# adaLN modulation and gate recomputed as VectorE dot products against a broadcast SiLU(c), with the gate row passed through a DRAM scratch tile

A Trainium2 kernel in Tile, reviewed for correctness before it was run.

## The reference

~~~python
import jax, jax.numpy as jnp
from jax import lax
import numpy as np
D_MODEL = 4096
BATCH = 1
SEQ = 256
DEPTH = 1
HEAD_DIM = 128
D_MIX = D_MODEL
W_A = D_MIX // 2
W_B = D_MIX - W_A
N_GROUPS_A = W_A // HEAD_DIM
N_GROUPS_B = W_B // HEAD_DIM
CONV_A = 3
CONV_B = 31
D_IN = 4 * W_A + 3 * W_B
SPLITS = (W_A, 2 * W_A, 3 * W_A, 4 * W_A, 4 * W_A + W_B, 4 * W_A + 2 * W_B)
EPS = 1e-6
kernel_name = "hymba_style_conv_hybrid_adaln"
def _rmsnorm(x, g):
    xf = x.astype(jnp.float32)
    y = xf * lax.rsqrt(jnp.mean(xf * xf, axis=-1, keepdims=True) + EPS)
    return (y * g.astype(jnp.float32)).astype(x.dtype)
def _layernorm(x, g, b):
    xf = x.astype(jnp.float32)
    mu = jnp.mean(xf, axis=-1, keepdims=True)
    xc = xf - mu
    var = jnp.mean(xc * xc, axis=-1, keepdims=True)
    y = xc * lax.rsqrt(var + EPS) * g.astype(jnp.float32) + b.astype(jnp.float32)
    return y.astype(x.dtype)
def _causal_depthwise_conv(u, w):
    k, ch = w.shape
    return lax.conv_general_dilated(
        u, w[:, None, :].astype(u.dtype),
        window_strides=(1,), padding=((k - 1, 0),),
        dimension_numbers=("NWC", "WIO", "NWC"),
        feature_group_count=ch)
def setup_inputs(seed: int = 0) -> dict:
    key = jax.random.key(seed)
    ks = jax.random.split(key, 14)
    f32 = jnp.float32
    x = jax.random.normal(ks[0], (BATCH, SEQ, D_MODEL), f32)
    c = jax.random.normal(ks[1], (BATCH, D_MODEL), f32)
    norm_g = 1.0 + 0.01 * jax.random.normal(ks[2], (DEPTH, D_MODEL), f32)
    w_ada = 0.5 * D_MODEL ** -0.5 * jax.random.normal(ks[3], (DEPTH, D_MODEL, 3 * D_MODEL), f32)
    b_ada = 0.01 * jax.random.normal(ks[4], (DEPTH, 3 * D_MODEL), f32)
    w_in = D_MODEL ** -0.5 * jax.random.normal(ks[5], (DEPTH, D_MODEL, D_IN), f32)
    conv_a_w = CONV_A ** -0.5 * jax.random.normal(ks[6], (DEPTH, CONV_A, W_A), f32)
    conv_b_w = CONV_B ** -0.5 * jax.random.normal(ks[7], (DEPTH, CONV_B, W_B), f32)
    conv_b_b = 0.01 * jax.random.normal(ks[8], (DEPTH, W_B), f32)
    ln_b_g = 1.0 + 0.01 * jax.random.normal(ks[9], (DEPTH, W_B), f32)
    ln_b_b = 0.01 * jax.random.normal(ks[10], (DEPTH, W_B), f32)
    w_out = D_MIX ** -0.5 * jax.random.normal(ks[11], (DEPTH, D_MIX, D_MODEL), f32)
    final_g = 1.0 + 0.01 * jax.random.normal(ks[12], (D_MODEL,), f32)
    return {"x": x, "c": c, "norm_g": norm_g, "w_ada": w_ada, "b_ada": b_ada,
            "w_in": w_in, "conv_a_w": conv_a_w, "conv_b_w": conv_b_w,
            "conv_b_b": conv_b_b, "ln_b_g": ln_b_g, "ln_b_b": ln_b_b,
            "w_out": w_out, "final_g": final_g}
def reference(x, c, norm_g, w_ada, b_ada, w_in, conv_a_w, conv_b_w, conv_b_b,
              ln_b_g, ln_b_b, w_out, final_g):
    c_act = jax.nn.silu(c)
    for l in range(DEPTH):
        mod = c_act @ w_ada[l] + b_ada[l]
        shift, scale, gate = jnp.split(mod, 3, axis=-1)
        h = _rmsnorm(x, norm_g[l]) * (1.0 + scale[:, None, :]) + shift[:, None, :]
        proj = jnp.einsum("bsd,de->bse", h, w_in[l])
        a_b, a_c, a_x, a_z, b_v, b_g, b_z = jnp.split(proj, SPLITS, axis=-1)
        y_a = a_b * _causal_depthwise_conv(a_c * a_x, conv_a_w[l]) * jax.nn.silu(a_z)
        u = b_v * jax.nn.sigmoid(b_g)
        u = _causal_depthwise_conv(u, conv_b_w[l]) + conv_b_b[l]
        y_b = jax.nn.silu(_layernorm(u, ln_b_g[l], ln_b_b[l])) * jax.nn.silu(b_z)
        y = jnp.concatenate([y_a, y_b], axis=-1)
        x = x + gate[:, None, :] * jnp.einsum("bse,ed->bsd", y, w_out[l])
    return _rmsnorm(x, final_g)
_first_inputs = setup_inputs
def setup_inputs(seed=0):
    import zlib
    import numpy as np
    out = dict(_first_inputs(seed))
    spreads = {}
    factors = {}
    for name, (base, spread) in spreads.items():
        noise = np.random.default_rng([zlib.crc32(name.encode()), seed]).standard_normal(out[name].shape)
        drawn = base * np.exp(spread * noise) if base else spread * noise
        out[name] = __import__('jax').numpy.asarray(drawn.astype(out[name].dtype))
    for name, factor in factors.items():
        out[name] = (out[name] * factor).astype(out[name].dtype)
    return out
_narrow_inputs = setup_inputs
def setup_inputs(seed=0):
    out = dict(_narrow_inputs(seed))
    wider = {'norm_g': 12.0,
     'b_ada': 7.54,
     'conv_b_b': 12.0,
     'ln_b_g': 12.0,
     'ln_b_b': 12.0,
     'final_g': 6.48}
    for name, times in wider.items():
        mean = out[name].mean()
        out[name] = (mean + times * (out[name] - mean)).astype(out[name].dtype)
    return out
_drawn_inputs = setup_inputs
def setup_inputs(seed=0):
    import zlib
    import numpy as np
    out = dict(_drawn_inputs(seed))
    spreads = {}
    factors = {'conv_b_b': 2.865, 'ln_b_g': 4.431, 'ln_b_b': 5.396}
    for name, (base, spread) in spreads.items():
        noise = np.random.default_rng([zlib.crc32(name.encode()), seed]).standard_normal(out[name].shape)
        drawn = base * np.exp(spread * noise) if base else spread * noise
        out[name] = __import__('jax').numpy.asarray(drawn.astype(out[name].dtype))
    for name, factor in factors.items():
        out[name] = (out[name] * factor).astype(out[name].dtype)
    return out
~~~

## The kernel before

This version passed the check below.

~~~python
from contextlib import ExitStack
import numpy as np
import concourse.bacc as bacc
import concourse.bass as bass
import concourse.tile as tile
from concourse import mybir
from concourse._compat import with_exitstack
from concourse.bass_utils import run_bass_kernel_spmd
from concourse.masks import make_identity
F32 = mybir.dt.float32
F32R = mybir.dt.float32r
AF = mybir.ActivationFunctionType
ALU = mybir.AluOpType
P = 128
D = 4096
S = 256
NS = S // P
KT = D // P
CT = 512
NE = 7 * 2048 // CT
NDT = D // CT
NB = 16
TAPS = 31
EPS = 1e-6
BLOCKS = (4, 4, 4, 6, 6, 8)
EARLY = {0: 12, 1: 10}
KD = 2
AHEAD = 1
LEAD = 2
KEEP = 3
HOLD = 5
GATE_PE = (0, 1)
GATE_RUN = {0: (0, 70), 1: (70, 115), 2: (115, 185), 3: (185, 231)}
A_SPAN = 5
CONV_END = 43
NORM_AT = 45
NORM_SPAN = 20
LOAD_AT = 1
TILE_SPAN = 4
O_BADA = 0
O_G = O_BADA + 64
O_CAW = O_G + 32
O_CBW = O_CAW + 48
O_CBB = O_CBW + NB * TAPS
O_LNG = O_CBB + NB
O_LNB = O_LNG + NB
PK = O_LNB + NB
def _segments():
    order = [16, 20, 17, 21, 18, 22, 19, 23]
    order += [e + i for i in range(4) for e in (4, 8, 0, 12)]
    order += [24, 25, 26, 27]
    segs, done = [], dict.fromkeys(order, 0)
    for b in range(len(BLOCKS)):
        for n, e in enumerate(order if (len(BLOCKS) - 1 - b) % 2 == 0 else order[::-1]):
            k0, k1 = done[e], sum(BLOCKS[:b + 1]) - (KD if n < EARLY.get(b, 0) else 0)
            done[e] = k1
            if n == 0 and b:
                segs[-1][0], segs[-1][3] = b, k1
            else:
                segs.append([b, e, k0, k1])
    return segs
SEGS = _segments()
FIRST_USE = {}
for _t, _k in enumerate(k for _, _, k0, k1 in SEGS for k in range(k0, k1, KD)):
    FIRST_USE.setdefault(_k, _t)
UNITS = [[0, KD]]
for _k in range(KD, KT, KD):
    if UNITS[1:] and UNITS[-1][1] == KD and FIRST_USE[_k] - FIRST_USE[_k - KD] < 4:
        UNITS[-1][1] += KD
    else:
        UNITS.append([_k, KD])
@with_exitstack
def decoder_block(ctx: ExitStack, tc: tile.TileContext, x, c, w_mod, w_gate, w_in, w_out, xt, pk, b_gate, final_g, out):
    nc = tc.nc
    const = ctx.enter_context(tc.tile_pool(name="const", bufs=1))
    big = ctx.enter_context(tc.tile_pool(name="big", bufs=33))
    ada = ctx.enter_context(tc.tile_pool(name="ada", bufs=1))
    raws = ctx.enter_context(tc.tile_pool(name="raws", bufs=10))
    split = ctx.enter_context(tc.tile_pool(name="split", bufs=3))
    pmm = ctx.enter_context(tc.tile_pool(name="pmm", bufs=3, space=bass.MemoryType.PSUM))
    pms = ctx.enter_context(tc.tile_pool(name="pms", bufs=2, space=bass.MemoryType.PSUM))
    def bigt(name, shape=(P, 2, 512), dtype=F32):
        return big.tile(list(shape), dtype, tag="a", name=name)
    def rawt(name, shape=(P, 2, 512)):
        return raws.tile(list(shape), F32, tag="r", name=name)
    def misc(name, shape=(P, 512)):
        return pms.tile(list(shape), F32, tag="m", name=name)
    ident = const.tile([P, P], F32, name="ident")
    make_identity(nc, ident)
    ones = const.tile([P, P], F32, name="ones")
    nc.gpsimd.memset(ones, 1.0)
    mean_w = const.tile([P, P], F32, name="mean_w")
    nc.gpsimd.memset(mean_w, 1.0 / (NB * P))
    cact = const.tile([P, KT], F32, name="cact")
    nc.sync.dma_start(cact, c[0].rearrange("(p j) -> p j", j=KT))
    nc.scalar.activation(out=cact, in_=cact, func=AF.Silu)
    pks = const.tile([P, PK], F32, name="pks")
    nc.scalar.dma_start(pks, pk)
    caw = pks[:, O_CAW:O_CAW + 48].rearrange("p (t k) -> p t k", k=3)
    cbw = pks[:, O_CBW:O_CBW + NB * TAPS].rearrange("p (t k) -> p t k", k=TAPS)
    xv = x[0].rearrange("(s p) d -> p s d", p=P)
    ov = out[0].rearrange("(s p) d -> p s d", p=P)
    def rsqrt(y, v, t):
        nc.scalar.activation(out=t, in_=v, func=AF.Sqrt)
        nc.vector.reciprocal(out=y, in_=t)
        nc.vector.tensor_tensor(out=t, in0=y, in1=y, op=ALU.mult)
        nc.vector.tensor_tensor(out=t, in0=t, in1=v, op=ALU.mult)
        nc.vector.tensor_scalar(out=t, in0=t, scalar1=-0.5, scalar2=1.5, op0=ALU.mult, op1=ALU.add)
        nc.vector.tensor_tensor(out=y, in0=y, in1=t, op=ALU.mult)
    def load_w(src, k0, name, keep=False):
        raw = rawt(f"{name}_r")
        nc.sync.dma_start(raw, src[k0 // KD])
        if keep:
            hi, lo = (bigt(f"{name}_{t}", (P, KD, CT), F32R) for t in "hl")
        else:
            hi, lo = (split.tile([P, KD, CT], F32R, tag=t, name=f"{name}_{t}") for t in "hl")
        nc.scalar.copy(hi, raw)
        nc.vector.tensor_tensor(out=lo, in0=raw, in1=hi.bitcast(F32), op=ALU.subtract)
        return hi, lo
    def products(ps, act, parts, k0, first, last, tokens=range(NS)):
        hi, lo = parts
        for i in range(KD):
            a = act[(k0 + i) // 2]
            f, l = first and i == 0, last and i == KD - 1
            for s in tokens:
                out = ps[s] if isinstance(ps, list) else ps[:, s]
                ah, al = (a[:, (k0 + i) % 2, h, s * P:(s + 1) * P] for h in range(2))
                nc.tensor.matmul(out, ah, hi[:, i], start=f, stop=False)
                nc.tensor.matmul(out, ah, lo[:, i], start=False, stop=False)
                nc.tensor.matmul(out, al, hi[:, i], start=False, stop=l)
    def split_act(dst, src):
        nc.scalar.copy(dst[:, :, 0], src)
        nc.vector.tensor_tensor(out=dst[:, :, 1], in0=src, in1=dst[:, :, 0].bitcast(F32), op=ALU.subtract)
    modT = const.tile([P, 64], F32, name="modT")
    gscT = const.tile([P, KT], F32, name="gscT")
    hT = {}
    def ada_cols(acc, raw, j):
        if j == 0:
            nc.vector.tensor_scalar(out=acc, in0=raw, scalar1=cact[:, 0:1], scalar2=None, op0=ALU.mult)
        else:
            nc.vector.scalar_tensor_tensor(out=acc, in0=raw, scalar=cact[:, j:j + 1], in1=acc, op0=ALU.mult, op1=ALU.add)
    def mod_steps(k0, n):
        state = {}
        m = 4 // n
        at = UNITS.index([k0, n])
        first_load = sum(KT * u // 4 for _, u in UNITS[:at])
        def step(j):
            raw = rawt(f"mod{k0}_{j}", (P, m, n * 256))
            nc.sync.dma_start(raw, w_mod[first_load + j // m].rearrange("p (m c) -> p m c", m=m))
            if j == 0:
                state["acc"] = ada.tile([P, n * 256], F32, tag="acc", name=f"modacc{k0}")
            for i in range(m):
                ada_cols(state["acc"], raw[:, i], j + i)
        def finish():
            acc = state["acc"].rearrange("p (q t c) -> p q t c", t=2, c=256)
            ps = misc(f"modps{k0}", (P, 2, n))
            for t in range(2):
                for i in range(n):
                    nc.tensor.matmul(ps[:, t, i:i + 1], acc[:, i // 2, t, (i % 2) * P:(i % 2 + 1) * P], ones[:, 0:1], start=True, stop=True)
            for t in range(2):
                col = 32 * t + k0
                nc.vector.tensor_tensor(out=modT[:, col:col + n], in0=ps[:, t], in1=pks[:, O_BADA + col:O_BADA + col + n], op=ALU.add)
            nc.vector.scalar_tensor_tensor(out=gscT[:, k0:k0 + n], in0=modT[:, 32 + k0:32 + k0 + n], scalar=1.0, in1=pks[:, O_G + k0:O_G + k0 + n], op0=ALU.add, op1=ALU.mult)
        return [lambda j=j: step(j) for j in range(0, KT, m)] + [finish]
    gate = {}
    def gate_steps(ci):
        state = {}
        cols = slice(ci * 1024, (ci + 1) * 1024)
        pe = ci in GATE_PE
        def load(j):
            raw = rawt(f"gate{ci}_{j}", (P, 1024))
            nc.sync.dma_start(raw, w_gate[ci, j])
            return raw
        def step_v(j):
            if j == 0:
                state["acc"] = ada.tile([P, 1024], F32, tag="acc", name=f"gateacc{ci}")
            ada_cols(state["acc"], load(j), j)
        def step_t(j):
            if j == 0:
                state["ps"] = pmm.tile([P, NS, CT], F32, tag="ps", name=f"gateps{ci}")
            raws_ = [load(j), load(j + 1)]
            for i in range(2):
                for h in range(2):
                    r = 32 * (2 * i + h)
                    nc.tensor.matmul(state["ps"][r:r + 1, 0], cact[:, j + i:j + i + 1], raws_[i][:, h * CT:(h + 1) * CT], start=j == 0, stop=j == KT - 2)
        def finish():
            g = gate[ci] = bigt(f"gate{ci}", (P, 1024))
            if pe:
                acc = ada.tile([P, 1024], F32, tag="acc", name=f"gateacc{ci}")
                nc.gpsimd.memset(acc, 0.0)
                nc.sync.dma_start(acc[1:2], b_gate[:, cols])
                for r in range(4):
                    nc.scalar.copy(acc[32 * r:32 * r + 1, (r % 2) * CT:(r % 2 + 1) * CT], state["ps"][32 * r:32 * r + 1, 0])
            else:
                acc = state["acc"]
                brow = rawt(f"brow{ci}", (1, 1024))
                nc.sync.dma_start(brow, b_gate[:, cols])
                nc.vector.tensor_tensor(out=acc[0:1], in0=acc[0:1], in1=brow, op=ALU.add)
            for h in range(2):
                ps = misc(f"gatesum{ci}_{h}")
                nc.tensor.matmul(ps, ones, acc[:, h * CT:(h + 1) * CT], start=True, stop=True)
                nc.scalar.copy(g[:, h * CT:(h + 1) * CT], ps)
        if pe:
            return [lambda j=j: step_t(j) for j in range(0, KT, 2)] + [finish]
        return [lambda j=j: step_v(j) for j in range(KT)] + [finish]
    def make_h(k0, n):
        if k0 + n <= 4 * len(kept):
            srcs = [kept[k // 4][:, k % 4:k % 4 + 2] for k in range(k0, k0 + n, 2)]
        else:
            xc = rawt(f"xc{k0}", (P, n, S))
            nc.sync.dma_start(xc, xt[:, k0:k0 + n])
            srcs = [xc[:, q:q + 2] for q in range(0, n, 2)]
        for q, src in enumerate(srcs):
            nc.vector.tensor_tensor(out=src, in0=src, in1=rstd.unsqueeze(1).broadcast_to([P, 2, S]), op=ALU.mult)
            for i in range(2):
                k = k0 + 2 * q + i
                nc.scalar.activation(out=src[:, i], in_=src[:, i], func=AF.Identity, scale=gscT[:, k:k + 1], bias=modT[:, k:k + 1])
            t = hT[k0 // 2 + q] = bigt(f"hT{k0 // 2 + q}", (P, 2, 2, S), F32R)
            split_act(t, src)
    kept = []
    def x_stats():
        ps = misc("x_ps", (P, S))
        for ci in range(8):
            xc = bigt(f"xs{ci}", (P, 4, S))
            nc.sync.dma_start(xc, xt[:, 4 * ci:4 * ci + 4])
            sq = xc
            if ci < KEEP:
                kept.append(xc)
                sq = bigt(f"xq{ci}", (P, 4, S))
            nc.scalar.activation(out=sq, in_=xc, func=AF.Square)
            if ci % 2 == 0:
                total = sq
                continue
            nc.vector.tensor_tensor(out=total, in0=total, in1=sq, op=ALU.add)
            for i in range(4):
                nc.tensor.matmul(ps, ones, total[:, i], start=ci + i == 1, stop=ci + i == 10)
        y = const.tile([P, S], F32, name="x_rstd")
        nc.vector.tensor_scalar(out=total[:, 2], in0=ps, scalar1=1.0 / D, scalar2=EPS, op0=ALU.mult, op1=ALU.add)
        rsqrt(y, total[:, 2], total[:, 3])
        return y
    first_steps = mod_steps(0, KD)
    for f in first_steps[:2]:
        f()
    rstd = x_stats()
    for f in first_steps[2:]:
        f()
    make_h(0, KD)
    queue = []
    def run_due(step):
        while queue and queue[0][0] <= step:
            queue.pop(0)[1]()
    def spread(work, start, end):
        queue.extend((start + i * (end - start) / len(work), f) for i, f in enumerate(work))
        queue.sort(key=lambda t: t[0])
    yT = {}
    def silu_gate_A(i, acc):
        p, xa, q, z = (acc[e] for e in (4 + i, 8 + i, i, 12 + i))
        tiles = {}
        def gates():
            nc.vector.tensor_tensor(out=p, in0=p, in1=xa, op=ALU.mult)
            nc.scalar.activation(out=z, in_=z, func=AF.Silu)
            nc.vector.tensor_tensor(out=q, in0=q, in1=z, op=ALU.mult)
        def conv(h, j):
            if j == 0:
                tiles[h] = bigt(f"yfA{i}_{h}", (P, 2, S))
            ct = 4 * i + 2 * h + j
            cc = slice((2 * h + j) * P, (2 * h + j + 1) * P)
            ps = misc(f"psA{ct}", (P, 2, S))
            for s in range(NS):
                nc.tensor.transpose(ps[:, 0, s * P:(s + 1) * P], p[:, s, cc], ident)
                nc.tensor.transpose(ps[:, 1, s * P:(s + 1) * P], q[:, s, cc], ident)
            y = tiles[h][:, j]
            nc.scalar.activation(out=y, in_=ps[:, 0], func=AF.Copy, scale=caw[:, ct, 2:3])
            for sh in (1, 2):
                nc.vector.scalar_tensor_tensor(out=y[:, sh:], in0=ps[:, 0, :S - sh], scalar=caw[:, ct, 2 - sh:3 - sh], in1=y[:, sh:], op0=ALU.mult, op1=ALU.add)
            nc.vector.tensor_tensor(out=y, in0=y, in1=ps[:, 1], op=ALU.mult)
            if j == 1:
                t = yT[2 * i + h] = bigt(f"yT{2 * i + h}", (P, 2, 2, S), F32R)
                split_act(t, tiles[h])
        return [gates] + [lambda h=h, j=j: conv(h, j) for h in range(2) for j in range(2)]
    uT, cv, zB = {}, {}, {}
    def glu_B(i, acc):
        v, g = acc[16 + i], acc[20 + i]
        nc.scalar.activation(out=g, in_=g, func=AF.Sigmoid)
        nc.vector.tensor_tensor(out=v, in0=v, in1=g, op=ALU.mult)
        u = uT[i] = bigt(f"uT{i}", (P, 4, S))
        for h in range(2):
            ps = misc(f"psU{i}_{h}", (P, 2, S))
            for j in range(2):
                for s in range(NS):
                    nc.tensor.transpose(ps[:, j, s * P:(s + 1) * P], v[:, s, (2 * h + j) * P:(2 * h + j + 1) * P], ident)
            nc.scalar.copy(u[:, 2 * h:2 * h + 2], ps)
        o = cv[i] = bigt(f"cv{i}", (P, 4, S))
        for j in range(4):
            ct = 4 * i + j
            nc.scalar.activation(out=o[:, j], in_=u[:, j], func=AF.Identity, scale=cbw[:, ct, TAPS - 1:TAPS], bias=pks[:, O_CBB + ct:O_CBB + ct + 1])
    def conv_tap(i, sh):
        u, o = uT[i], cv[i]
        pr = bigt(f"pr{i}_{sh}", (P, 4, S))
        for j in range(4):
            nc.scalar.activation(out=pr[:, j, sh:], in_=u[:, j, :S - sh], func=AF.Copy, scale=cbw[:, 4 * i + j, TAPS - 1 - sh:TAPS - sh])
        nc.vector.tensor_tensor(out=o[:, :, sh:], in0=o[:, :, sh:], in1=pr[:, :, sh:], op=ALU.add)
    def mean_B(src, name):
        t = bigt(f"{name}_t", (P, 4, S))
        nc.vector.tensor_tensor(out=t, in0=src[0], in1=src[1], op=ALU.add)
        nc.vector.tensor_tensor(out=t, in0=t, in1=src[2], op=ALU.add)
        nc.vector.tensor_tensor(out=t, in0=t, in1=src[3], op=ALU.add)
        nc.vector.tensor_tensor(out=t[:, :2], in0=t[:, :2], in1=t[:, 2:], op=ALU.add)
        ps = misc(f"{name}_ps", (P, S))
        for j in range(2):
            nc.tensor.matmul(ps, mean_w, t[:, j], start=j == 0, stop=j == 1)
        return ps
    def norm_B():
        state = {}
        def mean():
            state["mu"] = mean_B(cv, "mu")
        def center(i):
            nc.vector.tensor_tensor(out=cv[i], in0=cv[i], in1=state["mu"].unsqueeze(1).broadcast_to([P, 4, S]), op=ALU.subtract)
            sq = state[i] = bigt(f"sq{i}", (P, 4, S))
            nc.scalar.activation(out=sq, in_=cv[i], func=AF.Square)
        def var():
            ps = mean_B(state, "var")
            st = state["st"] = bigt("ln_st", (P, 3, S))
            nc.vector.tensor_scalar(out=st[:, 0], in0=ps, scalar1=EPS, scalar2=None, op0=ALU.add)
            rsqrt(st[:, 1], st[:, 0], st[:, 2])
        def scale(i):
            nc.vector.tensor_tensor(out=cv[i], in0=cv[i], in1=state["st"][:, 1:2].broadcast_to([P, 4, S]), op=ALU.mult)
            for j in range(4):
                ct = 4 * i + j
                nc.scalar.activation(out=cv[i][:, j], in_=cv[i][:, j], func=AF.Silu, scale=pks[:, O_LNG + ct:O_LNG + ct + 1], bias=pks[:, O_LNB + ct:O_LNB + ct + 1])
        return [mean] + [lambda i=i: center(i) for i in range(4)] + [var] + [lambda i=i: scale(i) for i in range(4)]
    def gate_B(i):
        z, o = zB[i], cv[i]
        for h in range(2):
            ps = misc(f"psZ{i}_{h}", (P, 2, S))
            for j in range(2):
                for s in range(NS):
                    nc.tensor.transpose(ps[:, j, s * P:(s + 1) * P], z[:, s, (2 * h + j) * P:(2 * h + j + 1) * P], ident)
            nc.vector.tensor_tensor(out=o[:, 2 * h:2 * h + 2], in0=o[:, 2 * h:2 * h + 2], in1=ps, op=ALU.mult)
            t = yT[8 + 2 * i + h] = bigt(f"yT{8 + 2 * i + h}", (P, 2, 2, S), F32R)
            split_act(t, o[:, 2 * h:2 * h + 2])
    plan = [(w_in[e], k) for _, e, k0, k1 in SEGS for k in range(k0, k1, KD)]
    end_in = len(plan)
    start_last = sum((k1 - k0) // KD for b, _, k0, k1 in SEGS if b < len(BLOCKS) - 1)
    conv_end = end_in + CONV_END
    plan += [(w_out[dt], k0 + k) for k0 in (0, KT // 2) for dt in range(NDT) for k in range(0, KT // 2, KD)]
    loaded = []
    step = 0
    def next_w():
        while len(loaded) <= min(step + AHEAD, len(plan) - 1):
            src, k = plan[len(loaded)]
            loaded.append(load_w(src, k, f"w{len(loaded)}", 0 <= len(loaded) - len(plan) + KT // 2 // KD < HOLD))
        parts = loaded[step]
        run_due(step)
        return parts
    hull = [(0, KD)]
    need = [(max(FIRST_USE[k] - LEAD, 1), k + n) for k, n in UNITS[1:]]
    while hull[-1][1] < KT:
        t0, n0 = hull[-1]
        hull.append(max((p for p in need if p[1] > n0), key=lambda p: ((p[1] - n0) / max(p[0] - t0, 0.1), p[0])))
    def due(done):
        return float(np.interp(done, [n for _, n in hull], [t for t, _ in hull]))
    for k, n in UNITS[1:]:
        work = mod_steps(k, n)
        queue.extend((due(k + n * (j + 1) / len(work)), f) for j, f in enumerate(work))
        queue.append((max(due(k + n) + 0.01, FIRST_USE[k] - LEAD + 0.02), lambda k=k, n=n: make_h(k, n)))
    for ci, (t0, t1) in GATE_RUN.items():
        spread(gate_steps(ci), start_last + t0, start_last + t1)
    acc = {}
    conv_start = None
    for b, e, k0, k1 in SEGS:
        ps = pmm.tile([P, NS, CT], F32, tag="ps", name=f"ps{k0}_{e}")
        for k in range(k0, k1, KD):
            parts = next_w()
            step += 1
            products(ps, hT, parts, k, k == k0, k + KD == k1)
        if k0 == 0:
            acc[e] = bigt(f"acc{e}")
            nc.scalar.copy(acc[e], ps)
        else:
            nc.vector.tensor_tensor(out=acc[e], in0=ps, in1=acc[e], op=ALU.add)
        if k1 < KT:
            continue
        if 20 <= e < 24:
            i = e - 20
            glu_B(i, acc)
            conv_start = conv_start or step
            w = (conv_end - conv_start) / 4
            spread([lambda i=i, sh=sh: conv_tap(i, sh) for sh in range(1, TAPS)], max(step, conv_start + i * w), conv_start + (i + 1) * w)
        elif e >= 24:
            zB[e - 24] = acc[e]
            nc.scalar.activation(out=acc[e], in_=acc[e], func=AF.Silu)
        elif 12 <= e < 16:
            work = silu_gate_A(e - 12, acc)
            spread(work, step, step + A_SPAN)
    work = norm_B()
    for i in range(4):
        work.insert(len(work) - 3 + i, lambda i=i: gate_B(i))
    spread(work, end_in + NORM_AT, end_in + NORM_AT + NORM_SPAN)
    res = {}
    for dt in range(NDT):
        ps = pmm.tile([P, NS, CT], F32, tag="ps", name=f"pa{dt}")
        for k in range(0, KT // 2, KD):
            parts = next_w()
            step += 1
            products(ps, yT, parts, k, k == 0, k + KD == KT // 2)
        o = res[dt] = bigt(f"o{dt}")
        nc.scalar.copy(o, ps)
    sums = const.tile([P, NS, NDT], F32, name="o_sums")
    dummy = const.tile([P, 1], F32, name="dummy")
    fgb = {}
    def finish_tile(dt, ps):
        o = res[dt]
        g = gate[dt // 2][:, (dt % 2) * CT:(dt % 2 + 1) * CT].unsqueeze(1).broadcast_to([P, NS, CT])
        fg = fgb[dt // 2][:, (dt % 2) * CT:(dt % 2 + 1) * CT].unsqueeze(1).broadcast_to([P, NS, CT])
        xr = resid[dt]
        def total():
            nc.vector.tensor_tensor(out=o, in0=ps, in1=o, op=ALU.add)
        def gated():
            nc.vector.tensor_tensor(out=o, in0=o, in1=g, op=ALU.mult)
        def residual():
            nc.vector.tensor_tensor(out=o, in0=o, in1=xr, op=ALU.add)
            squares(xr)
        def squares(t):
            for s in range(NS):
                nc.scalar.activation(out=t[:, s], in_=o[:, s], func=AF.Square, accum_out=sums[:, s, dt:dt + 1])
        def weighted():
            nc.vector.tensor_tensor(out=o, in0=o, in1=fg, op=ALU.mult)
        def ahead():
            nc.scalar.activation(out=dummy, in_=ones[:, 0:1], func=AF.Sqrt)
            nc.vector.tensor_tensor(out=o, in0=o, in1=g, op=ALU.mult)
            nc.vector.tensor_tensor(out=o, in0=o, in1=xr, op=ALU.add)
        def last(s):
            t = scratch[:, s]
            nc.vector.tensor_tensor(out=t, in0=ps[s], in1=g[:, s], op=ALU.mult)
            nc.vector.tensor_tensor(out=o[:, s], in0=o[:, s], in1=t, op=ALU.add)
            nc.scalar.activation(out=t, in_=o[:, s], func=AF.Square, accum_out=sums[:, s, dt:dt + 1])
            nc.vector.tensor_tensor(out=o[:, s], in0=o[:, s], in1=fg[:, s], op=ALU.mult)
        if dt == NDT - 1:
            scratch = bigt(f"t{dt}")
            return [ahead] + [lambda s=s: last(s) for s in range(NS)]
        return [total, gated, residual, weighted]
    resid = {}
    def load_resid(dt):
        if dt % 2 == 0:
            t = fgb[dt // 2] = bigt(f"fg{dt // 2}", (P, 1024))
            nc.sync.dma_start(t, final_g[dt * CT:dt * CT + 1024].partition_broadcast(P))
        xr = resid[dt] = bigt(f"xr{dt}")
        nc.sync.dma_start(xr, xv[:, :, dt * CT:(dt + 1) * CT])
    steps_d = KT // 2 // KD
    for dt in range(NDT):
        queue.append((step + steps_d * dt + LOAD_AT, lambda dt=dt: load_resid(dt)))
    queue.sort(key=lambda t: t[0])
    for dt in range(NDT - 1):
        ps = pmm.tile([P, NS, CT], F32, tag="ps", name=f"pb{dt}")
        for k in range(KT // 2, KT, KD):
            parts = next_w()
            step += 1
            products(ps, yT, parts, k, k == KT // 2, k + KD == KT)
        spread(finish_tile(dt, ps), step, step + TILE_SPAN)
    pss = [pms.tile([P, CT], F32, tag="m", name=f"pb{NDT - 1}_{s}") for s in range(NS)]
    held = {}
    for k in range(KT // 2, KT, KD):
        held[k] = next_w()
        step += 1
        if k == KT // 2 + 4 * KD:
            work = finish_tile(NDT - 1, pss)
            work.pop(0)()
        products(pss, yT, held[k], k, k == KT // 2, k + KD == KT, (0,))
    run_due(step + 4)
    for s in range(NS):
        if s == 1:
            for k in range(KT // 2, KT, KD):
                products(pss, yT, held[k], k, k == KT // 2, k + KD == KT, (1,))
        work[s]()
        v, y, t = (const.tile([P, 1], F32, name=f"o_{n}{s}") for n in "vyt")
        nc.vector.tensor_reduce(out=v, in_=sums[:, s], axis=mybir.AxisListType.X, op=ALU.add)
        nc.vector.tensor_scalar(out=v, in0=v, scalar1=1.0 / D, scalar2=EPS, op0=ALU.mult, op1=ALU.add)
        rsqrt(y, v, t)
        for dt in range(NDT):
            o = res[dt][:, s]
            if dt % 3 == 1:
                nc.scalar.activation(out=o, in_=o, func=AF.Copy, scale=y)
            else:
                nc.vector.tensor_scalar(out=o, in0=o, scalar1=y, scalar2=None, op0=ALU.mult)
            nc.sync.dma_start(ov[:, s, dt * CT:(dt + 1) * CT], o)
def _columns(a):
    a = np.asarray(a)
    a = a.reshape(-1, P, *a.shape[1:])
    return np.ascontiguousarray(np.moveaxis(a, 1, 0)).reshape(P, -1)
def kernel(x, c, norm_g, w_ada, b_ada, w_in, conv_a_w, conv_b_w, conv_b_b, ln_b_g, ln_b_b, w_out, final_g):
    x, c, final_g = np.asarray(x), np.asarray(c), np.asarray(final_g)
    wa = np.asarray(w_ada)[0].reshape(P, KT, 3, KT // 2, 256)
    arrays = {
        "x": x,
        "c": c,
        "w_mod": np.stack([
            wa[:, j:j + 4 // n, :2, k // 2:(k + n) // 2].transpose(0, 1, 3, 2, 4).reshape(P, 1024)
            for k, n in UNITS for j in range(0, KT, 4 // n)
        ]),
        "w_gate": np.ascontiguousarray(wa[:, :, 2].reshape(P, KT, 4, 1024).transpose(2, 1, 0, 3)),
        "w_in": np.ascontiguousarray(np.asarray(w_in)[0].reshape(KT // KD, KD, P, NE, CT).transpose(3, 0, 2, 1, 4)),
        "w_out": np.ascontiguousarray(np.asarray(w_out)[0].reshape(KT // KD, KD, P, NDT, CT).transpose(3, 0, 2, 1, 4)),
        "xt": np.ascontiguousarray(x[0].reshape(S, KT, P).transpose(2, 1, 0)),
        "pk": np.concatenate([
            _columns(np.asarray(b_ada)[0, :2 * D]), _columns(norm_g[0]), _columns(np.asarray(conv_a_w)[0].T),
            _columns(np.asarray(conv_b_w)[0].T), _columns(conv_b_b[0]), _columns(ln_b_g[0]), _columns(ln_b_b[0]),
        ], axis=1),
        "b_gate": np.ascontiguousarray(np.asarray(b_ada)[:, 2 * D:]),
        "final_g": final_g,
    }
    nc = bacc.Bacc("TRN2", target_bir_lowering=False, num_devices=1)
    args = {}
    for name, a in arrays.items():
        args[name] = nc.dram_tensor(f"in_{name}", a.shape, mybir.dt.from_np(a.dtype), kind="ExternalInput").ap()
    args["out"] = nc.dram_tensor("out", x.shape, F32, kind="ExternalOutput").ap()
    with tile.TileContext(nc) as tc:
        decoder_block(tc, **args)
    r = run_bass_kernel_spmd(nc, [{f"in_{n}": a for n, a in arrays.items()}], core_ids=[0])
    return r.results[0]["out"]
~~~

## The change

The change replaces the column-accumulate and PE-reduce form of the adaLN projection with row dot products. SiLU(c) is broadcast once to all partitions as `cB`, the host transposes `w_ada`, and one `tensor_tensor_reduce` per 1024-long piece multiplies, sums and carries the bias, so shift, scale and gate land directly in per-partition columns. The gate columns are transposed once, written as a row to the DRAM tile `gate_d`, and broadcast back tile by tile next to `final_g`. This removes the gate matmuls, the accumulator pool and the unit grouping, and three raw buffers pay for `cB`.

~~~diff
--- before.py
+++ after.py
@@ -28,10 +28,10 @@
 AHEAD = 1
 LEAD = 2
 KEEP = 3
 HOLD = 5
-GATE_PE = (0, 1)
-GATE_RUN = {0: (0, 70), 1: (70, 115), 2: (115, 185), 3: (185, 231)}
+ROW = 1024
+GATE_RUN = (0, 225)
 A_SPAN = 5
 CONV_END = 43
 NORM_AT = 45
 NORM_SPAN = 20
@@ -43,9 +43,10 @@
 O_CBW = O_CAW + 48
 O_CBB = O_CBW + NB * TAPS
 O_LNG = O_CBB + NB
 O_LNB = O_LNG + NB
-PK = O_LNB + NB
+O_BGATE = O_LNB + NB
+PK = O_BGATE + KT
 def _segments():
     order = [16, 20, 17, 21, 18, 22, 19, 23]
     order += [e + i for i in range(4) for e in (4, 8, 0, 12)]
     order += [24, 25, 26, 27]
@@ -62,21 +63,17 @@
 SEGS = _segments()
 FIRST_USE = {}
 for _t, _k in enumerate(k for _, _, k0, k1 in SEGS for k in range(k0, k1, KD)):
     FIRST_USE.setdefault(_k, _t)
-UNITS = [[0, KD]]
-for _k in range(KD, KT, KD):
-    if UNITS[1:] and UNITS[-1][1] == KD and FIRST_USE[_k] - FIRST_USE[_k - KD] < 4:
-        UNITS[-1][1] += KD
-    else:
-        UNITS.append([_k, KD])
 @with_exitstack
-def decoder_block(ctx: ExitStack, tc: tile.TileContext, x, c, w_mod, w_gate, w_in, w_out, xt, pk, b_gate, final_g, out):
+def decoder_block(ctx: ExitStack, tc: tile.TileContext, x, c, w_mod, w_gate, w_in, w_out, xt, pk, final_g, out):
     nc = tc.nc
     const = ctx.enter_context(tc.tile_pool(name="const", bufs=1))
     big = ctx.enter_context(tc.tile_pool(name="big", bufs=33))
-    ada = ctx.enter_context(tc.tile_pool(name="ada", bufs=1))
-    raws = ctx.enter_context(tc.tile_pool(name="raws", bufs=10))
+    cbc = ctx.enter_context(tc.tile_pool(name="cbc", bufs=1))
+    part = ctx.enter_context(tc.tile_pool(name="part", bufs=4))
+    dram = ctx.enter_context(tc.tile_pool(name="dram", bufs=1, space=bass.MemoryType.DRAM))
+    raws = ctx.enter_context(tc.tile_pool(name="raws", bufs=7))
     split = ctx.enter_context(tc.tile_pool(name="split", bufs=3))
     pmm = ctx.enter_context(tc.tile_pool(name="pmm", bufs=3, space=bass.MemoryType.PSUM))
     pms = ctx.enter_context(tc.tile_pool(name="pms", bufs=2, space=bass.MemoryType.PSUM))
     def bigt(name, shape=(P, 2, 512), dtype=F32):
@@ -90,11 +87,8 @@
     ones = const.tile([P, P], F32, name="ones")
     nc.gpsimd.memset(ones, 1.0)
     mean_w = const.tile([P, P], F32, name="mean_w")
     nc.gpsimd.memset(mean_w, 1.0 / (NB * P))
-    cact = const.tile([P, KT], F32, name="cact")
-    nc.sync.dma_start(cact, c[0].rearrange("(p j) -> p j", j=KT))
-    nc.scalar.activation(out=cact, in_=cact, func=AF.Silu)
     pks = const.tile([P, PK], F32, name="pks")
     nc.scalar.dma_start(pks, pk)
     caw = pks[:, O_CAW:O_CAW + 48].rearrange("p (t k) -> p t k", k=3)
     cbw = pks[:, O_CBW:O_CBW + NB * TAPS].rearrange("p (t k) -> p t k", k=TAPS)
@@ -132,78 +126,59 @@
         nc.scalar.copy(dst[:, :, 0], src)
         nc.vector.tensor_tensor(out=dst[:, :, 1], in0=src, in1=dst[:, :, 0].bitcast(F32), op=ALU.subtract)
     modT = const.tile([P, 64], F32, name="modT")
     gscT = const.tile([P, KT], F32, name="gscT")
+    gateT = const.tile([P, KT], F32, name="gateT")
+    cB = cbc.tile([P, D], F32, name="cB")
     hT = {}
-    def ada_cols(acc, raw, j):
-        if j == 0:
-            nc.vector.tensor_scalar(out=acc, in0=raw, scalar1=cact[:, 0:1], scalar2=None, op0=ALU.mult)
-        else:
-            nc.vector.scalar_tensor_tensor(out=acc, in0=raw, scalar=cact[:, j:j + 1], in1=acc, op0=ALU.mult, op1=ALU.add)
-    def mod_steps(k0, n):
+    def broadcast_c():
+        for q in range(D // ROW):
+            row = bigt(f"crow{q}", (P, ROW))
+            nc.sync.dma_start(row[:1], c[:, q * ROW:(q + 1) * ROW])
+            ps = pmm.tile([P, NS, CT], F32, tag="ps", name=f"cps{q}")
+            for h in range(2):
+                nc.tensor.matmul(ps[:, h], ones[:1], row[:1, h * CT:(h + 1) * CT], start=True, stop=True)
+            nc.scalar.activation(out=cB[:, q * ROW:(q + 1) * ROW], in_=ps, func=AF.Silu)
+    def ada_steps(name, srcs, bias, dst):
         state = {}
-        m = 4 // n
-        at = UNITS.index([k0, n])
-        first_load = sum(KT * u // 4 for _, u in UNITS[:at])
-        def step(j):
-            raw = rawt(f"mod{k0}_{j}", (P, m, n * 256))
-            nc.sync.dma_start(raw, w_mod[first_load + j // m].rearrange("p (m c) -> p m c", m=m))
-            if j == 0:
-                state["acc"] = ada.tile([P, n * 256], F32, tag="acc", name=f"modacc{k0}")
-            for i in range(m):
-                ada_cols(state["acc"], raw[:, i], j + i)
+        def step(q):
+            raw = rawt(f"{name}_{q}", (P, ROW))
+            nc.sync.dma_start(raw, srcs[q])
+            if q == 0:
+                state["part"] = part.tile([P, 4], F32, tag="part", name=f"part{name}")
+            p = state["part"]
+            nc.vector.tensor_tensor_reduce(out=raw, in0=raw, in1=cB[:, q * ROW:(q + 1) * ROW], scale=1.0, scalar=p[:, q - 1:q] if q else bias, op0=ALU.mult, op1=ALU.add, accum_out=dst if q == D // ROW - 1 else p[:, q:q + 1])
+        return [lambda q=q: step(q) for q in range(D // ROW)]
+    def mod_steps(k):
         def finish():
-            acc = state["acc"].rearrange("p (q t c) -> p q t c", t=2, c=256)
-            ps = misc(f"modps{k0}", (P, 2, n))
-            for t in range(2):
-                for i in range(n):
-                    nc.tensor.matmul(ps[:, t, i:i + 1], acc[:, i // 2, t, (i % 2) * P:(i % 2 + 1) * P], ones[:, 0:1], start=True, stop=True)
-            for t in range(2):
-                col = 32 * t + k0
-                nc.vector.tensor_tensor(out=modT[:, col:col + n], in0=ps[:, t], in1=pks[:, O_BADA + col:O_BADA + col + n], op=ALU.add)
-            nc.vector.scalar_tensor_tensor(out=gscT[:, k0:k0 + n], in0=modT[:, 32 + k0:32 + k0 + n], scalar=1.0, in1=pks[:, O_G + k0:O_G + k0 + n], op0=ALU.add, op1=ALU.mult)
-        return [lambda j=j: step(j) for j in range(0, KT, m)] + [finish]
+            nc.vector.scalar_tensor_tensor(out=gscT[:, k:k + 1], in0=modT[:, 32 + k:33 + k], scalar=1.0, in1=pks[:, O_G + k:O_G + k + 1], op0=ALU.add, op1=ALU.mult)
+        work = []
+        for t in (1, 0):
+            col = 32 * t + k
+            work += ada_steps(f"mod{k}_{t}", w_mod[k, t], pks[:, O_BADA + col:O_BADA + col + 1], modT[:, col:col + 1])
+        return work + [finish]
+    gate_d = dram.tile([D], F32, name="gate_d")
     gate = {}
-    def gate_steps(ci):
-        state = {}
-        cols = slice(ci * 1024, (ci + 1) * 1024)
-        pe = ci in GATE_PE
-        def load(j):
-            raw = rawt(f"gate{ci}_{j}", (P, 1024))
-            nc.sync.dma_start(raw, w_gate[ci, j])
-            return raw
-        def step_v(j):
-            if j == 0:
-                state["acc"] = ada.tile([P, 1024], F32, tag="acc", name=f"gateacc{ci}")
-            ada_cols(state["acc"], load(j), j)
-        def step_t(j):
-            if j == 0:
-                state["ps"] = pmm.tile([P, NS, CT], F32, tag="ps", name=f"gateps{ci}")
-            raws_ = [load(j), load(j + 1)]
-            for i in range(2):
-                for h in range(2):
-                    r = 32 * (2 * i + h)
-                    nc.tensor.matmul(state["ps"][r:r + 1, 0], cact[:, j + i:j + i + 1], raws_[i][:, h * CT:(h + 1) * CT], start=j == 0, stop=j == KT - 2)
-        def finish():
-            g = gate[ci] = bigt(f"gate{ci}", (P, 1024))
-            if pe:
-                acc = ada.tile([P, 1024], F32, tag="acc", name=f"gateacc{ci}")
-                nc.gpsimd.memset(acc, 0.0)
-                nc.sync.dma_start(acc[1:2], b_gate[:, cols])
-                for r in range(4):
-                    nc.scalar.copy(acc[32 * r:32 * r + 1, (r % 2) * CT:(r % 2 + 1) * CT], state["ps"][32 * r:32 * r + 1, 0])
-            else:
-                acc = state["acc"]
-                brow = rawt(f"brow{ci}", (1, 1024))
-                nc.sync.dma_start(brow, b_gate[:, cols])
-                nc.vector.tensor_tensor(out=acc[0:1], in0=acc[0:1], in1=brow, op=ALU.add)
-            for h in range(2):
-                ps = misc(f"gatesum{ci}_{h}")
-                nc.tensor.matmul(ps, ones, acc[:, h * CT:(h + 1) * CT], start=True, stop=True)
-                nc.scalar.copy(g[:, h * CT:(h + 1) * CT], ps)
-        if pe:
-            return [lambda j=j: step_t(j) for j in range(0, KT, 2)] + [finish]
-        return [lambda j=j: step_v(j) for j in range(KT)] + [finish]
+    def gate_finish():
+        ps = misc("gate_ps", (P, P))
+        nc.tensor.transpose(ps[:KT], gateT, ident)
+        row = rawt("gate_row", (P, P))
+        nc.scalar.copy(row[:KT], ps[:KT])
+        nc.sync.dma_start(gate_d.rearrange("(k p) -> k p", p=P), row[:KT])
+    def gate_steps():
+        work = [f for k in range(KT) for f in ada_steps(f"gate{k}", w_gate[k], pks[:, O_BGATE + k:O_BGATE + k + 1], gateT[:, k:k + 1])]
+        return work + [gate_finish]
+    plan = [(w_in[e], k) for _, e, k0, k1 in SEGS for k in range(k0, k1, KD)]
+    end_in = len(plan)
+    start_last = sum((k1 - k0) // KD for b, _, k0, k1 in SEGS if b < len(BLOCKS) - 1)
+    conv_end = end_in + CONV_END
+    plan += [(w_out[dt], k0 + k) for k0 in (0, KT // 2) for dt in range(NDT) for k in range(0, KT // 2, KD)]
+    loaded = []
+    step = 0
+    def load_ahead(last):
+        while len(loaded) <= min(last, len(plan) - 1):
+            src, k = plan[len(loaded)]
+            loaded.append(load_w(src, k, f"w{len(loaded)}", 0 <= len(loaded) - len(plan) + KT // 2 // KD < HOLD))
     def make_h(k0, n):
         if k0 + n <= 4 * len(kept):
             srcs = [kept[k // 4][:, k % 4:k % 4 + 2] for k in range(k0, k0 + n, 2)]
         else:
@@ -227,23 +202,25 @@
             if ci < KEEP:
                 kept.append(xc)
                 sq = bigt(f"xq{ci}", (P, 4, S))
             nc.scalar.activation(out=sq, in_=xc, func=AF.Square)
-            if ci % 2 == 0:
+            if ci == 0:
                 total = sq
-                continue
-            nc.vector.tensor_tensor(out=total, in0=total, in1=sq, op=ALU.add)
-            for i in range(4):
-                nc.tensor.matmul(ps, ones, total[:, i], start=ci + i == 1, stop=ci + i == 10)
+            else:
+                nc.vector.tensor_tensor(out=total, in0=total, in1=sq, op=ALU.add)
+        for i in range(4):
+            nc.tensor.matmul(ps, ones, total[:, i], start=i == 0, stop=i == 3)
         y = const.tile([P, S], F32, name="x_rstd")
         nc.vector.tensor_scalar(out=total[:, 2], in0=ps, scalar1=1.0 / D, scalar2=EPS, op0=ALU.mult, op1=ALU.add)
         rsqrt(y, total[:, 2], total[:, 3])
         return y
-    first_steps = mod_steps(0, KD)
-    for f in first_steps[:2]:
+    broadcast_c()
+    rstd = x_stats()
+    first_steps = [f for k in range(KD) for f in mod_steps(k)]
+    for f in first_steps[:-4]:
         f()
-    rstd = x_stats()
-    for f in first_steps[2:]:
+    load_ahead(AHEAD)
+    for f in first_steps[-4:]:
         f()
     make_h(0, KD)
     queue = []
     def run_due(step):
@@ -338,35 +315,27 @@
                     nc.tensor.transpose(ps[:, j, s * P:(s + 1) * P], z[:, s, (2 * h + j) * P:(2 * h + j + 1) * P], ident)
             nc.vector.tensor_tensor(out=o[:, 2 * h:2 * h + 2], in0=o[:, 2 * h:2 * h + 2], in1=ps, op=ALU.mult)
             t = yT[8 + 2 * i + h] = bigt(f"yT{8 + 2 * i + h}", (P, 2, 2, S), F32R)
             split_act(t, o[:, 2 * h:2 * h + 2])
-    plan = [(w_in[e], k) for _, e, k0, k1 in SEGS for k in range(k0, k1, KD)]
-    end_in = len(plan)
-    start_last = sum((k1 - k0) // KD for b, _, k0, k1 in SEGS if b < len(BLOCKS) - 1)
-    conv_end = end_in + CONV_END
-    plan += [(w_out[dt], k0 + k) for k0 in (0, KT // 2) for dt in range(NDT) for k in range(0, KT // 2, KD)]
-    loaded = []
-    step = 0
     def next_w():
-        while len(loaded) <= min(step + AHEAD, len(plan) - 1):
-            src, k = plan[len(loaded)]
-            loaded.append(load_w(src, k, f"w{len(loaded)}", 0 <= len(loaded) - len(plan) + KT // 2 // KD < HOLD))
+        load_ahead(step + AHEAD)
         parts = loaded[step]
         run_due(step)
         return parts
     hull = [(0, KD)]
-    need = [(max(FIRST_USE[k] - LEAD, 1), k + n) for k, n in UNITS[1:]]
+    need = [(max(FIRST_USE[k] - LEAD, 1), k + KD) for k in range(KD, KT, KD)]
     while hull[-1][1] < KT:
         t0, n0 = hull[-1]
         hull.append(max((p for p in need if p[1] > n0), key=lambda p: ((p[1] - n0) / max(p[0] - t0, 0.1), p[0])))
     def due(done):
         return float(np.interp(done, [n for _, n in hull], [t for t, _ in hull]))
-    for k, n in UNITS[1:]:
-        work = mod_steps(k, n)
-        queue.extend((due(k + n * (j + 1) / len(work)), f) for j, f in enumerate(work))
-        queue.append((max(due(k + n) + 0.01, FIRST_USE[k] - LEAD + 0.02), lambda k=k, n=n: make_h(k, n)))
-    for ci, (t0, t1) in GATE_RUN.items():
-        spread(gate_steps(ci), start_last + t0, start_last + t1)
+    for k in range(KD, KT):
+        work = mod_steps(k)
+        queue.extend((due(k + (j + 1) / len(work)), f) for j, f in enumerate(work))
+        if k % KD == KD - 1:
+            n = k + 1 - KD
+            queue.append((max(due(k + 1) + 0.01, FIRST_USE[n] - LEAD + 0.02), lambda n=n: make_h(n, KD)))
+    spread(gate_steps(), start_last + GATE_RUN[0], start_last + GATE_RUN[1])
     acc = {}
     conv_start = None
     for b, e, k0, k1 in SEGS:
         ps = pmm.tile([P, NS, CT], F32, tag="ps", name=f"ps{k0}_{e}")
@@ -444,8 +413,10 @@
     def load_resid(dt):
         if dt % 2 == 0:
             t = fgb[dt // 2] = bigt(f"fg{dt // 2}", (P, 1024))
             nc.sync.dma_start(t, final_g[dt * CT:dt * CT + 1024].partition_broadcast(P))
+            t = gate[dt // 2] = bigt(f"gate{dt // 2}", (P, 1024))
+            nc.sync.dma_start(t, gate_d[dt * CT:dt * CT + 1024].partition_broadcast(P))
         xr = resid[dt] = bigt(f"xr{dt}")
         nc.sync.dma_start(xr, xv[:, :, dt * CT:(dt + 1) * CT])
     steps_d = KT // 2 // KD
     for dt in range(NDT):
@@ -489,25 +460,22 @@
     a = a.reshape(-1, P, *a.shape[1:])
     return np.ascontiguousarray(np.moveaxis(a, 1, 0)).reshape(P, -1)
 def kernel(x, c, norm_g, w_ada, b_ada, w_in, conv_a_w, conv_b_w, conv_b_b, ln_b_g, ln_b_b, w_out, final_g):
     x, c, final_g = np.asarray(x), np.asarray(c), np.asarray(final_g)
-    wa = np.asarray(w_ada)[0].reshape(P, KT, 3, KT // 2, 256)
+    wa = np.asarray(w_ada)[0].reshape(D // ROW, ROW, 3, KT, P)
     arrays = {
         "x": x,
         "c": c,
-        "w_mod": np.stack([
-            wa[:, j:j + 4 // n, :2, k // 2:(k + n) // 2].transpose(0, 1, 3, 2, 4).reshape(P, 1024)
-            for k, n in UNITS for j in range(0, KT, 4 // n)
-        ]),
-        "w_gate": np.ascontiguousarray(wa[:, :, 2].reshape(P, KT, 4, 1024).transpose(2, 1, 0, 3)),
+        "w_mod": np.ascontiguousarray(wa[:, :, :2].transpose(3, 2, 0, 4, 1)),
+        "w_gate": np.ascontiguousarray(wa[:, :, 2].transpose(2, 0, 3, 1)),
         "w_in": np.ascontiguousarray(np.asarray(w_in)[0].reshape(KT // KD, KD, P, NE, CT).transpose(3, 0, 2, 1, 4)),
         "w_out": np.ascontiguousarray(np.asarray(w_out)[0].reshape(KT // KD, KD, P, NDT, CT).transpose(3, 0, 2, 1, 4)),
         "xt": np.ascontiguousarray(x[0].reshape(S, KT, P).transpose(2, 1, 0)),
         "pk": np.concatenate([
             _columns(np.asarray(b_ada)[0, :2 * D]), _columns(norm_g[0]), _columns(np.asarray(conv_a_w)[0].T),
             _columns(np.asarray(conv_b_w)[0].T), _columns(conv_b_b[0]), _columns(ln_b_g[0]), _columns(ln_b_b[0]),
+            _columns(np.asarray(b_ada)[0, 2 * D:]),
         ], axis=1),
-        "b_gate": np.ascontiguousarray(np.asarray(b_ada)[:, 2 * D:]),
         "final_g": final_g,
     }
     nc = bacc.Bacc("TRN2", target_bir_lowering=False, num_devices=1)
     args = {}
~~~

## The check

The check is the build for the chip, then a run in the instruction-level simulator with its race detector on. The run must end, and the outputs must be finite and agree with the reference within bounds. The ways it can end:

A. it passes
B. a data race: two accesses to the same memory (SBUF, PSUM or DRAM) that nothing orders, a PSUM bank conflict among them
C. a semaphore race: a wait that different increments can meet, or an increment or clear that is not ordered with a wait and can change what the wait sees
D. deadlock or hang: instructions wait on each other for ever, whether the build finds the cycle, the simulator stops, or the run times out
E. NaN or inf turns up in an output or on the way
F. wrong values: finite, but they differ from the reference by more than the check allows
G. a read of memory that was never written or still holds another tile's data, or an access out of bounds
H. the build refuses the kernel: no space, an operand or instruction that the hardware rules do not allow, or a check of the builder such as low-precision accumulation
I. the chip stops the program with an error

## The review, before the run

**Order of the gate row's write and its reads (least trusted).** `gate_d` has one writer, the last DMA in `gate_finish`. Its readers are the DMAs added to `load_resid`, `nc.sync.dma_start(t, gate_d[dt * CT:dt * CT + 1024].partition_broadcast(P))`. Tile orders accesses as they are traced, and tracing follows the `queue` keys, so the keys decide.

- The in-projection has 28 × 16 = 448 steps, so `end_in` = 448.
- Segments labelled with the last block take 27 × 4 + 7 = 115 steps. The 7 is the merged segment running k 18 to 32. Hence `start_last` = 333.
- `gate_steps()` returns 32 × 4 + 1 = 129 items, spread over 333 to 558. `gate_finish` is item 128, at 333 + 128 × 225 / 129 ≈ 556.3, so it is traced at step 557.
- The first half of the out-projection takes 64 steps, so `step` is 512 when `load_resid` is queued at `step + steps_d * dt + LOAD_AT`. The gate-reading trips are dt = 0, 2, 4 and 6, at 513, 529, 545 and 561.

Three of the four reads are traced before the only write. A read before any write has no producer to wait for. Tile can only make the later write wait for these reads, which fixes the wrong order in place.

At step 513 `gateT` does not hold all its columns either. `finish_tile(0, ps)` at step 520 finds `gate[0]` in the dictionary, so Python raises nothing, and `gated()` multiplies by whatever the DMA fetched. The old schedule gave each gate chunk its own deadline, the last at about 563 against a first use at 568. The single row needs every chunk before 513.

**Shapes and layouts.** `w_mod` is [k, t, q, p, r] and `w_gate` is [k, q, p, r]. Both match `cB[:, q * ROW:(q + 1) * ROW]`. Bias columns `O_BADA + 32 * t + k` and `O_BGATE + k` match `_columns`. The transpose of `gateT` gives [32, 128], and `(k p) -> k p` is the right order.

**Dot-product chain.** The bias seeds q = 0, `p[:, q - 1:q]` seeds the next pieces, and q = 3 writes `dst`. Every column read was written, and fp32 is adequate. Residual risk lies in the builder's acceptance of a pointer `scalar`, of a 1-D DRAM tile, and of the SiLU from a [P, 2, 512] input to a [P, 1024] output.

**SBUF.** The old pools were 33 + 1 + 10 + 6 = 50 slots of 4 KiB. The new ones are 33 + 4 (`cB`) + 7 + 6 = 50, plus 64 B of `part` before padding and about 128 B more constants. Total is about 211,000 B, under the roughly 208 KiB (212,992 B) that the Trainium skill's "SBUF — State Buffer" page gives as usable.

**PSUM.** `pmm` takes 3 × 2 banks and `pms` 2, eight in all. `gate_ps` is short-lived. Each group in `broadcast_c` has its own bank and starts cleanly.

**Slots and deadlock.** Raw tiles are short-lived, so seven suffice. `part` has four slots, and at most one modulation chain and one gate chain are open at a time. The first three gate tiles now take `big` slots later than before, which lowers pressure. `make_h` works in pairs and allocates no earlier than the old groups did.

**x statistics.** `total` accumulates all eight squares, then four matmuls form one group. Overwriting `total[:, 2]` follows their completion through `ps`. Safe.

**make_h ordering.** `due(k + 1) + 0.01` follows the `finish` of column k, and the hull keeps it ahead of `FIRST_USE`. Safe.

**Queues and DRAM.** Tile generates the DMA semaphores. Had the write been traced first, its completion would have ordered the reads.

The expected failure is the read of never-written `gate_d` at step 513. If nothing rejects the read itself, the NaN fill would surface in `o * g`.

A 3%, B 3%, C 1%, D 3%, E 23%, F 4%, G 50%, H 12%, I 1%

Forecast: G

## The result

The version produced NaN or inf.

~~~text
NonfiniteError: gate_d_96 has 131072 nan elements, 100%
~~~

## The repair

A later version passed the same check. Against the failing version:

~~~diff
--- before.py
+++ after.py
@@ -30,7 +30,7 @@
 KEEP = 3
 HOLD = 5
 ROW = 1024
-GATE_RUN = (0, 225)
+GATE_RUN = (0, 170)
 A_SPAN = 5
 CONV_END = 43
 NORM_AT = 45
~~~

## Why

**The fault.** The scratch row `gate_d` is read by three of its four readers before its only write. The line `GATE_RUN = (0, 225)` sets this order through the queue keys.

The only writer is the one DMA of `gate_finish`, `nc.sync.dma_start(gate_d.rearrange("(k p) -> k p", p=P), row[:KT])`. The readers are in `load_resid`: `nc.sync.dma_start(t, gate_d[dt * CT:dt * CT + 1024].partition_broadcast(P))`, reached for even `dt` only.

**The arithmetic.**
- The in-projection has 28 × 16 = 448 steps. The last block holds 27 × 4 + 7 = 115 of them, so `start_last` is 333.
- `gate_steps()` returns 32 × 4 + 1 = 129 items. `spread` places item i at 333 + i × 225 / 129, so `gate_finish` (i = 128) has key 556.3 and is traced at step 557.
- When the `load_resid` items are queued, `step` is 448 + 64 = 512 and `steps_d` is 8. The gate reads at dt = 0, 2, 4 and 6 have keys 513, 529, 545 and 561.

At key 513 only items 0 to 103 have run, which is 26 of the 32 gate columns. Columns 0 to 7, all that the first read needs, are already in `gateT`. They have simply not been sent to DRAM, because one DMA sends the whole row at the end.

Tile derives its dependencies from the traced order. A read with no earlier write has nothing to wait for, so the DMAs for dt = 0, 2 and 4 are ordered ahead of the write.

**The message.** `gate_d` has 4096 elements, yet the tool counts 131072. That is 128 × 1024, the shape of one `partition_broadcast` read in `load_resid`. 100% NaN fits memory that was never written, since the simulator fills such memory with NaN. A bad value written by `gate_finish` would have involved 32 × 128 elements at the write.

**A guard that went away.** Before the change, `finish()` itself set `gate[ci]`. A gate finished too late would have raised a missing-key error in `finish_tile`, where `gate[dt // 2]` is looked up. Now `load_resid` fills the dictionary, so the lookup succeeds whether or not the row exists.

**The repair.** Its one line, `GATE_RUN = (0, 170)`, moves `gate_finish` to 333 + 128 × 170 / 129 ≈ 501.7, traced at step 502. That is 11 steps before the first read. All four reads now follow the write in trace order, and Tile makes them wait for it. No arithmetic or layout is touched, and that version passes, so the dot products, the transpose and the broadcast were already right.

This cures the fault; it does not silence the check. The cure still rests on a number: by the same arithmetic, a span above about 181 would put the write after key 513 again (not run). An assertion in `load_resid` that `gate_finish` has already been traced would catch this order whatever the span (not run).

**Not settled.** The message does not say which of the three early reads was caught, although dt = 0 is the first traced. The suffix `_96` in the name is not explained by anything shown.

## On a chip

Yes: by the code, three of the four gate tiles would be loaded before the row is written, so output columns 0 to 3071 would be gated by whatever that DRAM held, and the final norm's row sums would spread the error to every column. The NaN fill belongs to the simulator; nothing shown says what the chip's memory would contain.

## The review in hindsight

The review named the cause and chose another letter. The deciding step was to work out the queue keys: `gate_finish` at 556.3 against reads at 513, 529, 545 and 561. The repair, which changes only the end of `GATE_RUN`, confirms it.

The letter was lost here: "The expected failure is the read of never-written `gate_d` at step 513. If nothing rejects the read itself, the NaN fill would surface in `o * g`." This assumed, without checking, that a read of unwritten memory is refused as such. Here the simulator did not refuse the read as one of unwritten memory. `gate_d` is the only tile of the pool `dram`, made with `bufs=1`, so it has no earlier tile. What remains is the NaN fill, and so a non-finite value.

The fallback also put the NaN too late. The tool reported it on `gate_d` with the element count of the DMA's read, before any `gated()` multiply.

## What to carry to other kernels

When several results with separate deadlines are merged into one buffer written once, the single write must come before the earliest reader, so recompute every schedule key against that reader. Tile orders accesses as they are traced: a read traced before the only write gets no wait for it. In this simulator, a float32 DRAM tile that was never written, like `gate_d`, shows up as NaN when it is read, and an element count equal to the read's access pattern points to the reader. Check too whether the change removed a lookup that used to fail when the producer was late.
